# A change to a kernel

A Trainium2 kernel in raw Bass. Each change is traced through the code before it is run; then its result is given, and at the end why.

## The inputs

From the reference program:

~~~python
D_MODEL = 1024
BATCH = 1
SEQ = 512
DEPTH = 2
HEAD_DIM = 64
N_HEADS_MOBA = 8
N_HEADS_DIL = 8
N_HEADS_EVEN = N_HEADS_MOBA + N_HEADS_DIL
EVEN_WIDTH = N_HEADS_EVEN * HEAD_DIM
MOBA_BLOCK = 256
MOBA_TOPK = 3
MOBA_Q_CHUNK = 32
DIL_PAIRS = ((128, 1), (512, 4), (2048, 16))
N_HEADS_DIFF = 8
DIFF_HEAD_DIM = 64
DIFF_WIDTH = N_HEADS_DIFF * 2 * DIFF_HEAD_DIM
DIFF_Q_BLOCK = 128
DIFF_EPS = 1e-5
D_FF = 2816
CONV_WIDTH = 3
ROPE_THETA = 10000.0
NORM_EPS = 1e-6
N_EVEN = (DEPTH + 1) // 2
N_ODD = DEPTH // 2
f32 = jnp.float32
RET_HEADS = 4
RET_QK_DIM = 128
RET_V_DIM = 256
MLSTM_HEADS = 4
MLSTM_QK_DIM = 128
MLSTM_V_DIM = 256
CONV_WIDTH_2 = 4
CHUNK = 128
D_FF_2 = -(-8 * D_MODEL // (3 * 256)) * 256
ROPE_BASE = 10000.0
NORM_EPS_2 = 1e-5
DEEPNORM_ALPHA = (2 * DEPTH) ** 0.25
DEEPNORM_BETA = (8 * DEPTH) ** -0.25
RET_QK = RET_HEADS * RET_QK_DIM
RET_V = RET_HEADS * RET_V_DIM
ML_QK = MLSTM_HEADS * MLSTM_QK_DIM
ML_V = MLSTM_HEADS * MLSTM_V_DIM
def setup_inputs(seed=0):
    out = dict(first_inputs(seed))
    for name, value in second_inputs(seed + 1).items():
        if name != "x":
            out[name + "_2"] = value
    return out
def setup_inputs(seed=0):
    import zlib
    import numpy as np
    out = dict(_drawn_inputs(seed))
    spreads = {}
    factors = {'odd_lambda_q1': 3.726,
     'odd_lambda_k2': 8.0,
     'b_merge_2': 8.0,
     'conv_b_2': 8.0,
     'ret_norm_g_2': 36.179,
     'mlstm_norm_g_2': 34.876}
    for name, (base, spread) in spreads.items():
        noise = np.random.default_rng([zlib.crc32(name.encode()), seed]).standard_normal(out[name].shape)
        drawn = base * np.exp(spread * noise) if base else spread * noise
        out[name] = __import__('jax').numpy.asarray(drawn.astype(out[name].dtype))
    for name, factor in factors.items():
        out[name] = (out[name] * factor).astype(out[name].dtype)
    return out
~~~

## The kernel

This version passes the check below. Parts that the changes do not touch are left out, as marked.

~~~python
import math
from contextlib import ExitStack
import numpy as np
import concourse.bass as bass
from concourse import mybir
from concourse.alu_op_type import AluOpType as ALU
F32 = mybir.dt.float32
F32R = mybir.dt.float32r
BF16 = mybir.dt.bfloat16
ACT = mybir.ActivationFunctionType
AX_X = mybir.AxisListType.X
P = 128
S = 512
D = 1024
DT = D // P
TB = S // P
D_FF = 2816
FT = D_FF // P
# ... lines 19 to 22 left out
DEPTH = 2
ALPHA = (2 * DEPTH) ** 0.25
# ... lines 25 to 50 left out
    def fm(name, layer, k, c0, c1):
        for c in range(c0, c1, 256):
            for k0 in range(0, k // P, 4):
                out.append((name, layer, k0, min(4, k // P - k0), c, 256))
# ... lines 55 to 91 left out
RAW, HL = 3, 4
SUMSQ, SUM, SPREAD, SPARE = 4, 5, 6, 7
ON_POOL = 6
# ... lines 95 to 102 left out
        if flow not in self.sems:
# ... lines 104 to 107 left out
    def mark(self, flow, *keys, by=1):
        self.count[flow] = self.count.get(flow, 0) + by
        for key in keys:
            self.at[flow, key] = self.count[flow]
        return self.sem(flow), by
    def after(self, flow, key):
        value = self.at.get((flow, key), 0)
        assert value or not self.final, (flow, key)
        return self.sem(flow), value
class Counting:
    def matmul(self, *a, **k):
        return self
# ... lines 120 to 124 left out
        self.engine, self.passed = engine, {}
    def wait_ge(self, sem, value):
        if value > self.passed.get(sem.name, 0):
            self.passed[sem.name] = value
            self.engine.wait_ge(sem, value)
class Memory:
    def __init__(self, nc, banks):
        self.banks = banks
        self.bank = [banks[:, b * S:(b + 1) * S] for b in range(8)]
# ... lines 134 to 138 left out
        self.h_hi = at("h_hi", [P, DT, S], F32R, h)
        self.h_lo = at("h_lo", [P, DT, S], F32R, h + 16 * K)
# ... lines 141 to 143 left out
        self.scr = [at(f"scratch{i}", [P, S], F32, big + 88 * K + 2 * K * i) for i in range(4)]
# ... lines 145 to 152 left out
        self.ones = small("ones", P)
        self.eps = small("eps", 2)
        self.masks = small("masks_bf16", 6 * P, BF16)
        self.stats = small("stats", 256)
        self.scr += [small(f"scratch{4 + i}", S) for i in range(2)]
        self.r_bc = small("inverse_rms", S)
        self.tally = small("diagonals", S)
# ... lines 160 to 162 left out
        for st in "ed":
# ... lines 164 to 172 left out
        self.hid_hi = [at(f"hid_hi_{i}", [P, FT, S], F32R, big) for i in range(4)]
        self.hid_lo = [at(f"hid_lo_{i}", [P, FT, S], F32R, big + 44 * K) for i in range(4)]
# ... lines 175 to 191 left out
        self.mix_hi = two("mix_hi", [P, DT, S], F32R, 0)
        self.mix_lo = two("mix_lo", [P, DT, S], F32R, 16 * K)
    def p(self, name, i=0, n=1):
        return self.par[:, PARAMS[name][0] + i:PARAMS[name][0] + i + n]
    def mask_row(self, g, width):
        return self.scr[4 + g // (DT // 2)][:, S - width:S]
    def bank_pair(self, b, width):
        return self.banks[:, b * S:(b + 2) * S].rearrange("p (c s) -> p c s", c=2)[:, :, 0:width]
    def col_pair(self, m, what, i):
        return self.stats[:, 16 * (m % 8):16 * (m % 8) + 32].rearrange("p (c k) -> p c k", c=2)[:, :, 4 * what + i]
    def col(self, m, what, i=0, n=1):
        return self.stats[:, 16 * (m % 8) + 4 * what + i:16 * (m % 8) + 4 * what + i + n]
f32 = lambda ap: ap.bitcast(F32)
every_column = lambda column: column.to_broadcast([P, P])
table = lambda tables, name: tables[:, TABLES[name][0]:sum(TABLES[name])]
HEAD_BATCHES = {5: (0, 3), 8: (3, 6), 10: (6, 8)}
# ... lines 208 to 220 stand in the diff
    def tm(self, beside):
        for panel in range(2):
            for n in range(DT // 2):
                self.next_unit()
                if n == DT // 2 - 1:
                    yield panel
                next(beside, None)
        for _ in beside:
            pass
# ... lines 230 to 254 left out
def pe_program(e, fl, m):
    w = Once(e)
    mark, after, bank = fl.mark, fl.after, m.bank
    freed = [None] * 8
    at = {"unit": 0, "turn": 0}
    def bank_is_free(b):
        if freed[b]:
            w.wait_ge(*after(*freed[b]))
    def unit_is_split():
        u = at["unit"]
        at["unit"] += 1
# ... lines 266 to 272 stand in the diff
            f0 = tile0 + 2 * panel
            kt = 0
            while kt < k_tiles:
                u = unit_is_split()
# ... lines 277 to 282 stand in the diff
                    for step, (wt, a) in enumerate(((wh, hi), (wh, lo), (wl, hi))):
                        for j, b in enumerate(banks):
                            if kt == 0 and step == 0:
                                bank_is_free(b)
                            mm = e.matmul(bank[b][:, :], wt[:, k, j * P:(j + 1) * P], a[:, kt, :],
                                          start=kt == 0 and step == 0, stop=kt == k_tiles - 1 and step == 2)
                    kt += 1
                mm.then_inc(*mark("gemm", ("unit", u), *[("tile", st, f0 + j) for j in range(2) if kt == k_tiles]))
# ... lines 291 to 296 stand in the diff
                after_panel()
    def gemm_tm(st, hi, lo, ready, evacuated, beside):
        for panel in range(2):
            for kt0 in range(0, DT, 2):
                u = unit_is_split()
                wh = m.w_hi[u % HL][:, :].rearrange("p (k c) -> p k c", k=2)
                wl = m.w_lo[u % HL][:, :].rearrange("p (k c) -> p k c", k=2)
                for k in range(2):
                    kt = kt0 + k
                    w.wait_ge(*after(ready[0], (ready[2], kt)))
                    w.wait_ge(*after(ready[1], (ready[2], kt)))
                    for pair in ((0, 1), (2, 3)):
                        for step, (a, wt) in enumerate(((hi, wh), (lo, wh), (hi, wl))):
                            for t in pair:
                                if kt == 0 and step == 0:
                                    bank_is_free(t)
                                mm = e.matmul(bank[t][:, :], a[:, kt, t * P:(t + 1) * P], wt[:, k, :],
# ... lines 314 to 318 left out
                if kt != DT - 1:
                    mm.then_inc(*mark("gemm", ("unit", u)))
                next(beside, None)
        for _ in beside:
            pass
    def keep_clock(n):
        w.wait_ge(*after("masks", 0))
        bank_is_free(SPARE)
        for _ in range(n):
            e.matmul(bank[SPARE][:, :], m.ident_bf, m.causal_t_bf, start=True, stop=True)
    def sum_square(tile, first, last, *keys):
        w.wait_ge(*after("small_in", 2))
        bank_is_free(SUMSQ)
        for tb in range(TB):
# ... lines 333 to 338 stand in the diff
        for f in (6, 7):
            w.wait_ge(*after("squared", (st, f)))
            sum_square(m.scr[4 + f % 2], False, f == 7, (st, f))
        freed[SUMSQ] = ("root", st)
    def spread_columns(b, first):
        for tb in range(TB):
            mm = e.matmul(bank[b][:, tb * P:(tb + 1) * P], every_column(m.stats[:, first + tb:first + tb + 1]), m.ident[:, :],
                          start=tb == 0, stop=True, skip_group_check=True)
        return mm
    def spread_inverse(st):
        w.wait_ge(*after("r_col", st))
        bank_is_free(SPREAD)
        spread_columns(SPREAD, 208).then_inc(*mark("spread", st))
    def spread_for_products(st):
        spread_inverse(st)
        freed[SPREAD] = ("r_bc", st)
    def attention(st):
# ... lines 356 to 400 left out
        def head_squares(n):
# ... lines 402 to 405 left out
            for tb in range(TB):
                mm = e.matmul(bank[b][:, tb:tb + 1], m.scr[4 + n % 2][:, tb * P:(tb + 1) * P], m.ones[:, 0:1],
# ... lines 408 to 427 left out
        ready = ("h_hi", "h_lo", st)
        if st == "e":
            gemm_fm("eq", DT, DT, m.h_hi, m.h_lo, ready, lambda f: ("rope_t", ("eq", f)),
                    after_panel=lambda: (flush_squares(st), spread_for_products(st)))
        else:
            gemm_fm("dq", DT, DT, m.h_hi, m.h_lo, ready, lambda f: ("rope_t", ("dq", f)),
                    beside=lambda: flush_squares(st), after_panel=lambda: spread_for_products(st))
# ... lines 435 to 437 left out
        for what, g, i in attention_steps(st):
# ... lines 439 to 448 left out
            elif what == "finish_next":
                for _ in finishing:
                    pass
                finishing = finish_heads(g, i)
        return lambda: [None for _ in finishing]
    def ffn(tag, st, conv):
        ready = ("h_hi", "h_lo", st)
        for panel in range(FT // 2):
            first = conv and panel == 0
            gemm_fm("g" + tag, 2, DT, m.h_hi, m.h_lo, ready, lambda f: ("gate_in" if conv else "gate_act", (tag, f)), 2 * panel,
# ... lines 459 to 495 stand in the diff
        ready = ("h_hi", "h_lo", st)
        def products(kind, h, score_banks, prepare_banks):
            if kind == "m":
                b = prepare_banks[h % 2]
                w.wait_ge(*after("row_max", L))
                w.wait_ge(*after("tables_in", "select" + L))
                bank_is_free(b)
# ... lines 503 to 557 left out
        for kt in range(DT):
# ... lines 559 to 561 left out
        freed[GB] = ("row_z", L)
# ... lines 563 to 566 left out
        for tb in range(TB):
            e.transpose(bank[6][:, tb * 4:tb * 4 + 4], m.row[2][layer][R, tb * P:(tb + 1) * P], m.ident[R, R])
        w.wait_ge(*after("row_floor", L))
        for tb in range(TB):
            t1 = e.transpose(bank[6][:, 16 + tb * 4:20 + tb * 4], m.row[0][layer][R, tb * P:(tb + 1) * P], m.ident[R, R])
        t1.then_inc(*mark("row_columns", L))
        freed[6] = ("floor", L)
        gemm_tm("mv" + L, m.h_hi, m.h_lo, ready, lambda panel, t: ("v_act" if t % 2 else "v_dve", ("m" + L, panel, t)), begin("m"))
        finish("m")
        def gated(kind, name):
# ... lines 577 to 587 left out
            for panel in range(DT // 2):
                gemm_fm(name + L, 2, DT, m.h_hi, m.h_lo, ready, lambda f: ("out_gate", (kind + L, f)), 2 * panel)
# ... lines 590 to 592 left out
        gated("r", "rg")
        for panel in range(DT // 2):
            gemm_fm("ga" + L, 2, DT, m.h_hi, m.h_lo, ready, lambda f: ("merge_gate", ("r" + L, f)), 2 * panel)
            gemm_fm("pr" + L, 2, DT, m.z_hi[layer], m.z_lo[layer], ("z_hi", "z_lo", "r" + L), lambda f: ("merged_r", (L, f)), 2 * panel)
        gated("m", "mo")
# ... lines 598 to 604 stand in the diff
    assert at["unit"] == N_UNITS
def act_program(e, fl, m, x_in):
    w = Once(e)
    mark, after, bank, scr, stats = fl.mark, fl.after, m.bank, m.scr, m.stats
    at = {"unit": 0, "split": 0}
    def split_unit():
        u = at["split"]
        if u < N_UNITS:
            n = UNITS[u][3] * UNITS[u][5]
            w.wait_ge(*after(f"raw_landed{u % RAW}", u))
            if u >= HL:
                w.wait_ge(*after("gemm", ("unit", u - HL)))
            e.activation(m.w_hi[u % HL][:, 0:n], m.raw[u % RAW][:, 0:n], ACT.Copy).then_inc(*mark("w_hi", u))
# ... lines 618 to 622 left out
    walk = Panels(next_unit)
    def square(st, f):
        if f == 0:
            e.activation(m.tally[:, :], m.x[:, 0, :], ACT.Square).then_inc(*mark("squared", (st, 0)))
            return
        if f >= 3:
            w.wait_ge(*after("tally", (st, f - 2)))
        e.activation(scr[4 + f % 2][:, :], m.x[:, f, :], ACT.Square).then_inc(*mark("squared", (st, f)))
    def root(st, eps, summed):
        w.wait_ge(*after("sumsq", summed))
        e.activation(stats[:, 208:212], bank[SUMSQ][:, 0:TB], ACT.Sqrt, bias=m.eps[:, eps:eps + 1],
                     scale=1.0 / D).then_inc(*mark("root", st))
# ... lines 635 to 642 stand in the diff
                    e.activation(m.h_hi[:, f, :], m.x[:, f, :], ACT.Copy, scale=m.p(gain, f)).then_inc(*mark("h_hi", (st, f)))
            for f, _ in tiles:
                w.wait_ge(*after("x_new", (gemm, f)))
                square(st, f)
    def attention(st):
# ... lines 648 to 719 left out
        for _ in walk.fm(DT, DT):
# ... lines 721 to 725 left out
        for panel in walk.tm(early_scores()):
            for t in (1, 3):
                w.wait_ge(*after("gemm", ("tm", st + "v", panel, t)))
                e.activation(v[:, t, panel * 512:(panel + 1) * 512], bank[t][:, :], ACT.Copy,
                             scale=stats[:, 208 + t:209 + t]).then_inc(*mark("v_act", (st, panel, t)))
# ... lines 731 to 749 left out
        for f, _ in tiles:
            w.wait_ge(*after(made, (tag, f)))
            e.activation(m.hid_hi[int(tag)][:, f, :], scr[2 + f % 2][:, :], ACT.Copy).then_inc(*mark("hid_hi", (tag, f)))
    def conv_ffn(tag, st):
        def last_tap(f, channels, t):
            e.activation(scr[t][:, :], scr[4 + f % 2][:, :], ACT.Identity, bias=m.p("fconv_b" + tag, channels),
                         scale=m.p("fconv_w" + tag, 2 * 2 * FT + channels)).then_inc(*mark("last_tap", (tag, channels)))
# ... lines 757 to 765 left out
        for panel in range(FT // 2):
            first = panel == 0
# ... lines 768 to 771 left out
            for tiles in walk.fm(2, DT, 2 * panel):
                for f, _ in tiles:
                    w.wait_ge(*after("value_in", (tag, f)))
                    if f >= 2:
                        w.wait_ge(*after("hid_lo", (tag, f - 2)))
                    last_tap(f, FT + f, 2 + f % 2)
                hidden(tag, tiles, "hid")
    def ffn(tag):
        for panel in range(FT // 2):
            for tiles in walk.fm(2, DT, 2 * panel):
                for f, b in tiles:
                    w.wait_ge(*after("gemm", ("tile", "g" + tag, f)))
                    if f >= 2:
                        w.wait_ge(*after("value_in", (tag, f - 2)))
# ... lines 786 to 805 stand in the diff
            for j in range(2):
                c0 = (2 * panel + j) * width
                copy = e.activation(dst[:, t, c0:c0 + DV], bank[t][:, j * DV:(j + 1) * DV], ACT.Copy)
            copy.then_inc(*mark("v_act", (key, panel, t)))
    def outputs(kind, h):
        for tb in range(TB):
            c = h * TB + tb
            w.wait_ge(*after("outputs", (kind + L, h, tb)))
            e.activation(m.tm[kind][layer][:, tb, h * DV:(h + 1) * DV], bank[4 + tb][:, 0:DV],
                         ACT.Copy).then_inc(*mark("out_row", (kind + L, h, tb)))
            if kind == "m":
                e.activation(stats[:, 48 + c:49 + c], bank[4 + tb][:, DV:DV + 1],
                             ACT.Copy).then_inc(*mark("out_den", (kind + L, h, tb)))
    def gates(h, b):
# ... lines 820 to 823 left out
        for sb in range(TB):
            bias = stats[:, 64 + sb * NH2 + h:65 + sb * NH2 + h]
# ... lines 826 to 843 left out
        for panel in range(DT // 2):
            for tiles in walk.fm(2, DT, 2 * panel):
                for f, b in tiles:
                    w.wait_ge(*after("gemm", ("tile", ("rg" if kind == "r" else "mo") + L, f)))
# ... lines 848 to 855 left out
    def merge_gates(kind, panel):
        for tiles in walk.fm(2, DT, 2 * panel):
            for f, b in tiles:
                w.wait_ge(*after("gemm", ("tile", ("ga" if kind == "r" else "gb") + L, f)))
# ... lines 860 to 863 left out
                e.activation(scr[f % 2][:, :], bank[b][:, :], ACT.Sigmoid,
                             bias=m.p("b_merge" + L, (kind == "m") * DT + f)).then_inc(*mark("merge_gate", (kind + L, f)))
# ... lines 866 to 877 left out
    for n, st in enumerate("ed"):
        rest = attention(st)
# ... lines 880 to 886 left out
    for layer in range(DEPTH):
        L = str(layer)
        for tiles in walk.fm(DT, DT):
            for f, b in tiles:
                w.wait_ge(*after("gemm", ("tile", "qk" + L, f)))
# ... lines 892 to 895 left out
        for panel in walk.tm(iter(())):
# ... lines 897 to 900 left out
        e.activation(stats[:, 32:48], stats[:, 0:32].rearrange("p (c two) -> p c two", two=2)[:, :, 1], ACT.Sqrt,
                     bias=m.eps[:, 1:2]).then_inc(*mark("head_root", "r" + L))
        R = slice(0, NH2)
        z, _, a_row, _ = [t[layer] for t in m.row]
# ... lines 905 to 912 left out
        e.activation(tmp, tmp, ACT.Ln, bias=m.ones[R, 0:1]).then_inc(*mark("row_ln", L))
        for tiles in walk.fm(DT, DT):
            for f, b in tiles:
                w.wait_ge(*after("gemm", ("tile", "mqk" + L, f)))
# ... lines 917 to 919 left out
            for f, _ in tiles:
# ... lines 921 to 923 left out
                e.activation(scr[f % 2][:, :], scr[2 + f % 2][:, :], ACT.Identity, bias=m.p("mconv_b" + L, f),
                             scale=m.p("mconv_w" + L, 3 * DT + f)).then_inc(*mark("mqk_tap3", (L, f)))
# ... lines 926 to 931 left out
        for panel in walk.tm(early_gates()):
# ... lines 933 to 938 left out
        e.activation(stats[:, 32:48], stats[:, 32:48], ACT.Sqrt).then_inc(*mark("head_root", "m" + L))
        gated("r", ACT.Silu)
        for panel in range(DT // 2):
            merge_gates("r", panel)
            for _ in walk.fm(2, DT, 2 * panel):
                pass
        gated("m", ACT.Sigmoid)
        for panel in range(DT // 2):
            merge_gates("m", panel)
            for tiles in walk.fm(2, DT, 2 * panel):
# ... lines 949 to 959 stand in the diff
    at = {"unit": 0, "split": 0}
    swapped = []
    def split_unit():
        u = at["split"]
        if u < N_UNITS:
            n = UNITS[u][3] * UNITS[u][5]
            w.wait_ge(*after("w_hi", u))
            e.tensor_tensor(m.w_lo[u % HL][:, 0:n], m.raw[u % RAW][:, 0:n], f32(m.w_hi[u % HL][:, 0:n]),
                            ALU.subtract).then_inc(*mark("w_lo", u))
            at["split"] += 1
    def next_unit():
        while at["split"] < min(at["unit"] + HL, N_UNITS):
            split_unit()
        at["unit"] += 1
    walk = Panels(next_unit)
    def inverse_root(st):
# ... lines 976 to 990 stand in the diff
                               ALU.mult, ALU.subtract).then_inc(*mark("h_lo", (st, f)))
    def add_swapped():
        for key, f, dst, sin in swapped:
            sw = scr[2 + f % 2]
            w.wait_ge(*after(f"halves_swapped{f % 2}", (key, f)))
            e.tensor_tensor(sw[:, :], sw[:, :], sin, ALU.mult).then_inc(*mark("sin", (key, f)))
            w.wait_ge(*after("sin", (key, f)))
            e.tensor_tensor(dst, dst, sw[:, :], ALU.add).then_inc(*mark("roped", (key, f)))
# ... lines 999 to 1001 left out
        for f, _ in tiles:
# ... lines 1003 to 1006 left out
    def attention(st):
        q, k, v, prob, prob_t = m.q[st], m.k[st], m.v[st], m.prob[st], m.prob_t[st]
        results = 2 if st == "e" else 1
        def rope(key, dst, scale, beside, first):
            for tiles in walk.fm(DT, DT, beside=beside):
                if first:
                    first()
                    first = None
                for f, b in tiles:
                    w.wait_ge(*after("gemm", ("tile", key, f)))
# ... lines 1017 to 1145 left out
        for panel in walk.tm(early_scores()):
# ... lines 1147 to 1186 left out
            w.wait_ge(*after("gemm", ("tile", gemm + tag, f)))
# ... lines 1188 to 1194 left out
        for f, _ in tiles:
# ... lines 1196 to 1198 left out
    def conv_ffn(tag, st):
        for panel in range(FT // 2):
# ... lines 1201 to 1203 left out
            for tiles in walk.fm(2, DT, 2 * panel):
                scaled("value_in", tag, "v", st, tiles)
                taps(tag, tiles, FT, 2)
                for f, _ in tiles:
# ... lines 1208 to 1210 left out
                    e.tensor_tensor(t[:, :], t[:, :], scr[f % 2][:, :], ALU.mult).then_inc(*mark("hid", (tag, f)))
                hidden_low(tag, tiles)
    def ffn(tag):
        for panel in range(FT // 2):
            for _ in walk.fm(2, DT, 2 * panel):
                pass
            for tiles in walk.fm(2, DT, 2 * panel):
                for f, b in tiles:
                    w.wait_ge(*after("gemm", ("tile", "v" + tag, f)))
                    w.wait_ge(*after("gate_act", (tag, f)))
                    if f >= 2:
                        w.wait_ge(*after("hid_hi", (tag, f - 2)))
                        w.wait_ge(*after("hid_lo", (tag, f - 2)))
# ... lines 1224 to 1253 stand in the diff
            w.wait_ge(*after("gemm", ("tm", ("rv" if key == L else "mv") + L, panel, t)))
            for j in range(2):
                c0 = (2 * panel + j) * width
                copy = e.tensor_copy(dst[:, t, c0:c0 + DV], bank[t][:, j * DV:(j + 1) * DV])
            copy.then_inc(*mark("v_dve", (key, panel, t)))
    def products(kind, h, score_banks, prepare_banks):
        if kind == "m":
# ... lines 1261 to 1263 left out
            e.tensor_tensor(m.r_bc[:, :], bank[prepare_banks[h % 2]][:, :], m.causal_t_bf, ALU.add).then_inc(*mark("gate_mask", (L, h)))
# ... lines 1265 to 1300 left out
    def normalise_heads(kind):
# ... lines 1302 to 1304 left out
        for c in range(NH2 * TB):
            h, tb = c // TB, c % TB
# ... lines 1307 to 1337 left out
    def gated(kind):
        late = []
        def z_tiles():
            for f in late:
# ... lines 1342 to 1346 left out
                gain = m.p(("ret_g" if kind == "r" else "ml_g") + L, f)
# ... lines 1348 to 1354 left out
        for panel in range(DT // 2):
# ... lines 1356 to 1360 left out
        for _ in walk.fm(2, DT, 2 * panel):
            pass
        for tiles in walk.fm(2, DT, 2 * panel):
            for f, b in tiles:
                w.wait_ge(*after("gemm", ("tile", "pr" + L, f)))
# ... lines 1366 to 1368 left out
    def merge_mlstm(panel):
        for _ in walk.fm(2, DT, 2 * panel):
            pass
        for tiles in walk.fm(2, DT, 2 * panel):
            for f, b in tiles:
                w.wait_ge(*after("gemm", ("tile", "pm" + L, f)))
# ... lines 1375 to 1379 left out
            for f, _ in tiles:
                t = scr[2 + f % 2]
                w.wait_ge(*after("merged_m", (L, f)))
                e.tensor_tensor(t[:, :], t[:, :], m.y_ret[layer][:, f, :], ALU.add).then_inc(*mark("mix_sum", (L, f)))
            for f, _ in tiles:
                w.wait_ge(*after("mix_hi", (L, f)))
                e.tensor_tensor(m.mix_lo[layer][:, f, :], scr[2 + f % 2][:, :], f32(m.mix_hi[layer][:, f, :]),
                                ALU.subtract).then_inc(*mark("mix_lo", (L, f)))
# ... lines 1388 to 1391 left out
        low_part("e", f, "even_norm")
    w.wait_ge(*after("params_in", 0))
    w.wait_ge(*after("small_in", 2))
    w.wait_ge(*after("masks_in", 0))
# ... lines 1396 to 1404 stand in the diff
        if f < DT:
            w.wait_ge(*after("x_new", ("dn1", f)))
            e.scalar_tensor_tensor(m.x[:, f, :], m.x[:, f, :], m.p("final_norm", f), bank[SPREAD][:, :],
                                   ALU.mult, ALU.mult).then_inc(*mark("x_normed", ("r0", f)))
        if f:
            g = f - 1
            w.wait_ge(*after("h_hi", ("r0", g)))
            e.tensor_tensor(m.h_lo[:, g, :], m.x[:, g, :], f32(m.h_hi[:, g, :]), ALU.subtract).then_inc(*mark("h_lo", ("r0", g)))
    for layer in range(DEPTH):
        L = str(layer)
        rope = m.rope2[layer]
        turned = lambda f: (m.rq if f < NH2 else m.rk)[layer][:, f % NH2, :]
        for tiles in walk.fm(DT, DT):
            times_cos(L, tiles, turned, rope, "rope_copy")
        for panel in walk.tm(begin("r")):
# ... lines 1420 to 1423 left out
        for tiles in walk.fm(DT, DT):
# ... lines 1425 to 1429 left out
        for panel in walk.tm(begin("m")):
# ... lines 1431 to 1435 left out
        e.scalar_tensor_tensor(wide, den, -1.0, den, ALU.mult, ALU.max).then_inc(*mark("den_abs", L))
# ... lines 1437 to 1440 left out
        e.scalar_tensor_tensor(wide, den, 1e-5, den, ALU.mult, ALU.mult).then_inc(*mark("den_squared", L))
        w.wait_ge(*after("den_squared", L))
        e.tensor_tensor(stats[:, 32:48], stats[:, 0:32].rearrange("p (c two) -> p c two", two=2)[:, :, 1], wide,
                        ALU.add).then_inc(*mark("m_var", L))
        normalise_heads("m")
        gated("r")
        for panel in range(DT // 2):
            merge_ret(panel)
# ... lines 1449 to 1459 stand in the diff
    gains = PARAMS["subln"][0]
    def tally_squares(st):
        for f in range(1, ON_POOL):
            w.wait_ge(*after("squared", (st, f)))
# ... lines 1464 to 1482 stand in the diff
    e.dma_start(m.ident[:, :], table(tables, "ident")).then_inc(*mark("small_in", 1, by=16))
    e.dma_start(m.eps[:, :], table(tables, "eps")).then_inc(*mark("small_in", 2, by=16))
    for f in range(DT):
        w.wait_ge(*after(f"x_in{f}", 0))
    e.dma_start(m.masks_f32[:, :], table(tables, "masks")).then_inc(*mark("masks_in", 0, by=16))
    tally_squares("e")
    for n, st in enumerate("ed"):
        if n:
            w.wait_ge(*after("gemm", ("tile", "dn0", DT - 1)))
        e.dma_start(m.rope[st][:, :], table(tables, "rope64")).then_inc(*mark("tables_in", ("rope", st), by=16))
        if st == "e":
            w.wait_ge(*after("sumsq", ("e", 7)))
# ... lines 1495 to 1498 left out
        tally_squares("r0" if n else "d")
    for layer in range(DEPTH):
        L = str(layer)
        w.wait_ge(*after("gemm", ("tile", f"dn{1 + layer}", DT - 1)))
        e.dma_start(m.rope2[layer][:, :], table(tables, "rope128")).then_inc(*mark("tables_in", by=16))
        e.dma_start(m.decay[layer][:, :, :], table(tables, "decay")).then_inc(
# ... lines 1505 to 1514 stand in the diff
    at = {"unit": 0, "split": 3, "load": 0}
    def load_unit():
        u = at["load"]
        if u < N_UNITS:
            n = UNITS[u][3] * UNITS[u][5]
# ... lines 1520 to 1530 left out
    walk = Panels(next_unit)
    def swap(key, copied, half, before):
        for tiles in walk.fm(DT, DT):
            for f, _ in tiles:
# ... lines 1535 to 1540 left out
                for p0 in range(0, P, half):
                    p1 = p0 ^ half
                    d = e.dma_start(scr[2 + i][p0:p0 + half, :], scr[i][p1:p1 + half, :])
                    last = [(key, f)] if p0 + half == P else []
                    d.then_inc(*mark(f"halves_swapped{i}", *last, by=16))
    def through(tiles, k_tiles):
        for _ in walk.fm(tiles, k_tiles):
            pass
    for _ in range(2 * RAW):
        load_unit()
    for st in "ed":
        swap(st + "q", "rope_t", HD // 2, None)
        swap(st + "k", "rope_t", HD // 2, st + "q")
        for _ in walk.tm(iter(())):
# ... lines 1555 to 1558 left out
    for layer in range(DEPTH):
        swap(str(layer), "rope_copy", DK // 2, None)
        for _ in walk.tm(iter(())):
            pass
        through(DT, DT)
        for _ in walk.tm(iter(())):
            pass
        for _ in range(7):
# ... lines 1567 to 1573 left out
def build(nc, weights, params, tables, x_in, y_out):
    with ExitStack() as ctx:
        m = Memory(nc, ctx.enter_context(nc.psum_tensor("banks", [P, 8 * S], F32)))
        fl = Flows(lambda name: ctx.enter_context(nc.semaphore(name)))
# ... lines 1578 to 1587 left out
        for engine in (on_pe, on_act, on_dve, on_pool, on_sp):
# ... lines 1589 to 1636 left out
    for name, layer, k0, nk, c, w in weight_units():
# ... lines 1638 to 1643 left out
    tiles = lambda v: v.reshape(-1, P).T
    put("even_norm", tiles(a["even_norm"][0]))
    put("odd_norm", tiles(a["odd_norm"][0]))
# ... lines 1647 to 1650 left out
        L = str(l)
        put("ffn_norm" + L, tiles(a["ffn_norm"][l]))
# ... lines 1653 to 1675 left out
~~~

## The check

Each version is built for the chip and then run in the instruction-level simulator with its race detector on. The run must end, and the outputs must be finite and agree with the reference within bounds. A version can fail by a data race, a semaphore race, a deadlock, NaN or inf, wrong values, a read of memory that it has not written, or a refusal by the build. The simulator fills memory that was never written with NaN and refuses most reads of bytes that still belong to an earlier tile.

## Change 1, to the kernel above

~~~diff
--- before.py
+++ after.py
@@ -208,13 +208,16 @@
 class Panels:
     def __init__(self, next_unit):
         self.next_unit, self.turn = next_unit, 0
-    def fm(self, tiles, k_tiles, tile0=0, beside=None):
+    def fm(self, tiles, k_tiles, tile0=0, beside=None, in_third=None):
         for panel in range(tiles // 2):
             for _ in range(-(-k_tiles // 4)):
                 self.next_unit()
                 if beside:
                     beside()
                     beside = None
+                if in_third and panel == 2:
+                    in_third()
+                    in_third = None
             f, b = tile0 + 2 * panel, 2 * (self.turn % 2)
             self.turn += 1
             yield (f, b), (f + 1, b + 1)
@@ -266,7 +269,8 @@
         w.wait_ge(*after("w_hi", u))
         w.wait_ge(*after("w_lo", u))
         return u
-    def gemm_fm(st, tiles, k_tiles, hi, lo, ready, evacuated, tile0=0, beside=None, after_panel=None):
+    def gemm_fm(st, tiles, k_tiles, hi, lo, ready, evacuated, tile0=0, beside=None, after_panel=None,
+                in_third=None, split_end=False):
         for panel in range(tiles // 2):
             banks = [2 * (at["turn"] % 2), 2 * (at["turn"] % 2) + 1]
             at["turn"] += 1
@@ -277,6 +281,14 @@
                 nk = UNITS[u][3]
                 wh = m.w_hi[u % HL][:, 0:nk * 256].rearrange("p (k c) -> p k c", k=nk)
                 wl = m.w_lo[u % HL][:, 0:nk * 256].rearrange("p (k c) -> p k c", k=nk)
+                if split_end and panel == tiles // 2 - 1 and kt + nk == k_tiles:
+                    for j, b in enumerate(banks):
+                        for k in range(nk):
+                            for step, (wt, a) in enumerate(((wh, hi), (wh, lo), (wl, hi))):
+                                mm = e.matmul(bank[b][:, :], wt[:, k, j * P:(j + 1) * P], a[:, kt + k, :],
+                                              start=False, stop=k == nk - 1 and step == 2)
+                        mm.then_inc(*mark("gemm", ("tile", st, f0 + j), *[("unit", u)] * j))
+                    break
                 for k in range(nk):
                     w.wait_ge(*after(ready[0], (ready[2], kt)))
                     w.wait_ge(*after(ready[1], (ready[2], kt)))
@@ -291,6 +303,9 @@
                 if beside:
                     beside()
                     beside = None
+                if in_third and panel == 2:
+                    in_third()
+                    in_third = None
             for j, b in enumerate(banks):
                 freed[b] = evacuated(f0 + j)
             if after_panel and panel == 0:
@@ -333,6 +348,11 @@
             mm = e.matmul(bank[SUMSQ][:, tb:tb + 1], tile[:, tb * P:(tb + 1) * P], m.ones[:, 0:1],
                           start=first and tb == 0, stop=last, skip_group_check=True)
         mm.then_inc(*mark("sumsq", *keys))
+    def token_sums(b, tile, first, last):
+        for tb in range(TB):
+            mm = e.matmul(bank[b][:, tb:tb + 1], tile[:, tb * P:(tb + 1) * P], m.ones[:, 0:1],
+                          start=first and tb == 0, stop=last, skip_group_check=True)
+        return mm
     def flush_squares(st):
         w.wait_ge(*after("tally", (st, ON_POOL - 1)))
         sum_square(m.tally, True, False, (st, "tally"))
@@ -459,37 +479,47 @@
                     beside=(lambda: flush_squares(st)) if first else None,
                     after_panel=(lambda: spread_for_products(st)) if first else None)
             gemm_fm("v" + tag, 2, DT, m.h_hi, m.h_lo, ready, lambda f: ("value_in", (tag, f)), 2 * panel)
-        gemm_fm("dn" + tag, DT, FT, m.hid_hi[int(tag)], m.hid_lo[int(tag)], ("hid_hi", "hid_lo", tag), lambda f: ("x_new", ("dn" + tag, f)))
+        gemm_fm("dn" + tag, DT, FT, m.hid_hi[int(tag)], m.hid_lo[int(tag)], ("hid_hi", "hid_lo", tag), lambda f: ("x_new", ("dn" + tag, f)),
+                in_third=None if conv else lambda: centre("r" + str(int(tag) - 1), "dn" + tag), split_end=tag != "0")
+    def centre(st, gemm):
+        w.wait_ge(*after("tally", (gemm, 3)))
+        bank_is_free(SUM)
+        e.matmul(bank[SUM][:, :], m.ones[:, :], m.tally[:, :], start=True, stop=True).then_inc(*mark("x_sum", st))
+        freed[SUM] = ("centre", st)
     for layer, st in enumerate("ed"):
         rest = attention(st)
         gemm_fm(st + "o", DT, DT, m.o_hi[st], m.o_lo[st], ("o_hi", "o_lo", st), lambda f: ("x_new", (st + "o", f)), beside=rest)
         ffn(str(layer), f"f{layer}", True)
     flush_squares("r0")
-    keep_clock(9)
+    keep_clock(3)
     spread_inverse("r0")
     freed[SPREAD] = ("x_normed", ("r0", DT - 1))
-    keep_clock(12)
-    def layer_norm(st, last, clock_after):
-        w.wait_ge(*after("tally", (last, ON_POOL - 1)))
+    keep_clock(6)
+    def layer_norm(st, gemm, clock_after):
+        w.wait_ge(*after("sq_pool", (st, 5)))
+        bank_is_free(SUMSQ)
+        token_sums(SUMSQ, m.scr[0], True, False)
+        w.wait_ge(*after("tally", (gemm, 6)))
+        bank_is_free(SPREAD)
+        token_sums(SPREAD, m.tally, True, False)
+        w.wait_ge(*after("centred_sq", (st, 6)))
+        token_sums(SUMSQ, m.scr[1], False, False)
+        w.wait_ge(*after("x_new", (gemm, 7)))
+        token_sums(SPREAD, m.x[:, 7, :], False, True).then_inc(*mark("sumsq", (st, "sum")))
+        keep_clock(1)
+        w.wait_ge(*after("centred_sq", (st, 7)))
+        token_sums(SUMSQ, m.scr[2], False, True).then_inc(*mark("sumsq", (st, "squares")))
+        freed[SUMSQ] = ("var", st)
+        freed[SPREAD] = ("mean_sq", st)
+        w.wait_ge(*after("mean", st))
         bank_is_free(SUM)
-        e.matmul(bank[SUM][:, :], m.ones[:, :], m.tally[:, :], start=True, stop=False)
-        for f in (6, 7):
-            w.wait_ge(*after("x_new", (last, f)))
-            mm = e.matmul(bank[SUM][:, :], m.ones[:, :], m.x[:, f, :], start=False, stop=f == 7)
-        mm.then_inc(*mark("x_sum", st))
-        keep_clock(10)
-        squares = m.scr + [m.r_bc, m.tally]
-        for n, (f, flow) in enumerate(((3, "centred_sq"), (0, "sq_pool"), (4, "sq_dve"), (6, "sq_dve"))):
-            keep_clock(2)
-            w.wait_ge(*after(flow, (st, f)))
-            sum_square(squares[f], n == 0, n == 3, (st, f))
-        freed[SUM] = ("centred", (st, DT - 1))
-        freed[SUMSQ] = ("root", st)
-        keep_clock(9)
+        spread_columns(SUM, 212).then_inc(*mark("mean_row", st))
+        freed[SUM] = ("recentred", (st, 3))
+        keep_clock(2)
         spread_inverse(st)
         freed[SPREAD] = ("x_normed", (st, DT - 1))
         if clock_after:
-            keep_clock(12)
+            keep_clock(6)
     for layer in range(DEPTH):
         L = str(layer)
         st = "r" + L
@@ -598,7 +628,8 @@
         for panel in range(DT // 2):
             gemm_fm("gb" + L, 2, DT, m.h_hi, m.h_lo, ready, lambda f: ("merge_gate", ("m" + L, f)), 2 * panel)
             gemm_fm("pm" + L, 2, DT, m.z_hi[layer], m.z_lo[layer], ("z_hi", "z_lo", "m" + L), lambda f: ("merged_m", (L, f)), 2 * panel)
-        gemm_fm("wo" + L, DT, DT, m.mix_hi[layer], m.mix_lo[layer], ("mix_hi", "mix_lo", L), lambda f: ("x_new", ("wo" + L, f)))
+        gemm_fm("wo" + L, DT, DT, m.mix_hi[layer], m.mix_lo[layer], ("mix_hi", "mix_lo", L), lambda f: ("x_new", ("wo" + L, f)),
+                in_third=lambda: centre("u" + L, "wo" + L), split_end=True)
         layer_norm("u" + L, "wo" + L, True)
         ffn(str(2 + layer), "u" + L, False)
         layer_norm("r" + str(layer + 1), f"dn{2 + layer}", layer < DEPTH - 1)
@@ -635,8 +666,12 @@
     def copy_inverse(st):
         w.wait_ge(*after("spread", st))
         e.activation(m.r_bc[:, :], bank[SPREAD][:, :], ACT.Copy).then_inc(*mark("r_bc", st))
+    def load_root_table():
+        e.activation(stats[:, 248:249], m.ones[:, 0:1], ACT.Sqrt)
     def residual(gemm, st, k_tiles, gain, beside=None):
         for tiles in walk.fm(DT, k_tiles, beside=beside):
+            if not gain and tiles[0][0] == DT - 2:
+                load_root_table()
             if gain:
                 for f, _ in tiles:
                     w.wait_ge(*after("x_new", (gemm, f)))
@@ -786,20 +821,39 @@
                     e.activation(scr[f % 2][:, :], bank[b][:, :], ACT.Silu).then_inc(*mark("gate_act", (tag, f)))
             for tiles in walk.fm(2, DT, 2 * panel):
                 hidden(tag, tiles, "value_in")
-        for _ in walk.fm(DT, FT):
-            pass
-    def layer_norm(st, gain, shift, split):
-        squares = scr + [m.r_bc, m.tally]
+    def layer_norm(st, gemm, k_tiles, shift, split):
+        def centre():
+            load_root_table()
+            w.wait_ge(*after("x_sum", st))
+            e.activation(m.r_bc[:, :], bank[SUM][:, :], ACT.Copy, scale=-2.0 / D).then_inc(*mark("centre", st))
+        def centred_square(f, s):
+            e.activation(scr[s][:, :], m.x[:, f, :], ACT.Square).then_inc(*mark("centred_sq", (st, f)))
+        for tiles in walk.fm(DT, k_tiles, in_third=centre):
+            if tiles[0][0] == 4:
+                for f in range(4):
+                    w.wait_ge(*after("centred", (st, f)))
+                    centred_square(f, f)
+        for f in (4, 5):
+            w.wait_ge(*after("x_new", (gemm, f)))
+            centred_square(f, f)
+        for f in (6, 7):
+            w.wait_ge(*after("x_new", (gemm, f)))
+            w.wait_ge(*after("sq_pool", (st, f - 5)))
+            centred_square(f, f - 5)
+        w.wait_ge(*after("sumsq", (st, "sum")))
+        e.activation(stats[:, 212:216], bank[SPREAD][:, 0:TB], ACT.Copy, scale=-1.0 / D).then_inc(*mark("mean", st))
+        e.activation(stats[:, 216:220], bank[SPREAD][:, 0:TB], ACT.Square, scale=1.0 / D).then_inc(*mark("mean_sq", st))
+        w.wait_ge(*after("var", st))
+        e.activation(stats[:, 208:212], stats[:, 220:224], ACT.Sqrt, bias=m.eps[:, 1:2]).then_inc(*mark("root", st))
+        w.wait_ge(*after("mean_row", st))
+        e.activation(m.r_bc[:, :], bank[SUM][:, :], ACT.Copy).then_inc(*mark("mean_copy", st))
+        if split:
+            for f in range(DT):
+                w.wait_ge(*after("x_normed", (st, f)))
+                e.activation(m.h_hi[:, f, :], m.x[:, f, :], ACT.Identity, bias=m.p(shift, f)).then_inc(*mark("h_hi", (st, f)))
         for f in range(DT):
-            w.wait_ge(*after("centred", (st, f)))
-            e.activation(squares[f][:, :], m.x[:, f, :], ACT.Square).then_inc(*mark("centred_sq", (st, f)))
-        root(st, 1, (st, 6))
-        for f in range(DT):
-            w.wait_ge(*after("x_normed", (st, f)))
-            if split:
-                e.activation(m.h_hi[:, f, :], scr[f % 4][:, :], ACT.Identity,
-                             bias=m.p(shift, f)).then_inc(*mark("h_hi", (st, f)))
-            e.activation(m.x[:, f, :], scr[f % 4][:, :], ACT.Identity, bias=m.p(shift, f)).then_inc(*mark("x_shifted", (st, f)))
+            w.wait_ge(*after("h_lo" if split else "x_normed", (st, f)))
+            e.activation(m.x[:, f, :], m.x[:, f, :], ACT.Identity, bias=m.p(shift, f)).then_inc(*mark("x_shifted", (st, f)))
     def keep_odd(dst, key, panel, width):
         for t in (1, 3):
             w.wait_ge(*after("gemm", ("tm", ("rv" if key == L else "mv") + L, panel, t)))
@@ -949,11 +1003,9 @@
                 for f, _ in tiles:
                     w.wait_ge(*after("mix_sum", (L, f)))
                     e.activation(m.mix_hi[layer][:, f, :], scr[2 + f % 2][:, :], ACT.Copy).then_inc(*mark("mix_hi", (L, f)))
-        for _ in walk.fm(DT, DT):
-            pass
-        layer_norm("u" + L, "ln1_g" + L, "ln1_b" + L, True)
+        layer_norm("u" + L, "wo" + L, DT, "ln1_b" + L, True)
         ffn(str(2 + layer))
-        layer_norm("r" + str(layer + 1), "ln2_g" + L, "ln2_b" + L, layer < DEPTH - 1)
+        layer_norm("r" + str(layer + 1), f"dn{2 + layer}", FT, "ln2_b" + L, layer < DEPTH - 1)
 def dve_program(e, fl, m):
     w = Once(e)
     mark, after, bank, scr, stats = fl.mark, fl.after, m.bank, m.scr, m.stats
@@ -976,15 +1028,32 @@
         r_col = stats[:, 208:212]
         w.wait_ge(*after("root", st))
         e.reciprocal(r_col, r_col).then_inc(*mark("r_col", st))
-    def residual(gemm, st, k_tiles, scale, gain=None, beside=None):
+    def residual(gemm, st, k_tiles, gain=None, beside=None):
         for tiles in walk.fm(DT, k_tiles, beside=beside):
             for f, b in tiles:
                 w.wait_ge(*after("gemm", ("tile", gemm, f)))
-                e.scalar_tensor_tensor(m.x[:, f, :], m.x[:, f, :], scale, bank[b][:, :],
-                                       ALU.mult, ALU.add).then_inc(*mark("x_new", (gemm, f)))
+                e.tensor_tensor(m.x[:, f, :], m.x[:, f, :], bank[b][:, :], ALU.add).then_inc(*mark("x_new", (gemm, f)))
             if gain:
                 for f, _ in tiles:
                     low_part(st, f, gain)
+    def centred_residual(gemm, st, k_tiles):
+        def centre():
+            w.wait_ge(*after("centre", st))
+            for f in range(4):
+                w.wait_ge(*after("x_new", (gemm, f)))
+                e.tensor_tensor(m.x[:, f, :], m.x[:, f, :], m.r_bc[:, :], ALU.add).then_inc(*mark("centred", (st, f)))
+            for f in range(4, DT):
+                e.scalar_tensor_tensor(m.x[:, f, :], m.x[:, f, :], ALPHA, m.r_bc[:, :],
+                                       ALU.mult, ALU.add).then_inc(*mark("prepared", (st, f)))
+        for tiles in walk.fm(DT, k_tiles, in_third=centre):
+            for f, b in tiles:
+                w.wait_ge(*after("gemm", ("tile", gemm, f)))
+                if f < 4:
+                    e.scalar_tensor_tensor(m.x[:, f, :], m.x[:, f, :], ALPHA, bank[b][:, :],
+                                           ALU.mult, ALU.add).then_inc(*mark("x_new", (gemm, f)))
+                else:
+                    w.wait_ge(*after("prepared", (st, f)))
+                    e.tensor_tensor(m.x[:, f, :], m.x[:, f, :], bank[b][:, :], ALU.add).then_inc(*mark("x_new", (gemm, f)))
     def low_part(st, f, gain):
         w.wait_ge(*after("h_hi", (st, f)))
         e.scalar_tensor_tensor(m.h_lo[:, f, :], m.x[:, f, :], m.p(gain, f), f32(m.h_hi[:, f, :]),
@@ -1224,30 +1293,29 @@
                     e.tensor_tensor(scr[2 + f % 2][:, :], bank[b][:, :], scr[f % 2][:, :],
                                     ALU.mult).then_inc(*mark("value_in", (tag, f)))
                 hidden_low(tag, tiles)
-    def layer_norm(st, last, gain, shift, split):
-        squares = scr + [m.r_bc, m.tally]
-        w.wait_ge(*after("x_sum", st))
-        for f in range(DT):
-            w.wait_ge(*after("x_new", (last, f)))
-            e.scalar_tensor_tensor(m.x[:, f, :], bank[SUM][:, :], -1.0 / D, m.x[:, f, :],
-                                   ALU.mult, ALU.add).then_inc(*mark("centred", (st, f)))
-        for f in (4, 6):
-            w.wait_ge(*after("centred_sq", (st, f + 1)))
-            e.tensor_tensor(squares[f][:, :], squares[f][:, :], squares[f + 1][:, :], ALU.add).then_inc(*mark("sq_dve", (st, f)))
+    def layer_norm(st, gain, shift, split):
+        def recentre(f):
+            e.tensor_tensor(m.x[:, f, :], m.x[:, f, :], bank[SUM][:, :], ALU.add).then_inc(*mark("recentred", (st, f)))
+        w.wait_ge(*after("sumsq", (st, "squares")))
+        w.wait_ge(*after("mean_sq", st))
+        e.scalar_tensor_tensor(stats[:, 220:224], bank[SUMSQ][:, 0:TB], 1.0 / D, stats[:, 216:220],
+                               ALU.mult, ALU.subtract).then_inc(*mark("var", st))
         inverse_root(st)
+        w.wait_ge(*after("mean_row", st))
+        for f in (0, 1):
+            recentre(f)
         w.wait_ge(*after("spread", st))
         for f in range(DT + 1):
+            if f in (1, 2):
+                recentre(f + 1)
             if f < DT:
-                if f >= 4:
-                    w.wait_ge(*after("x_shifted", (st, f - 4)))
-                    if split:
-                        w.wait_ge(*after("h_lo", (st, f - 4)))
-                e.scalar_tensor_tensor(scr[f % 4][:, :], m.x[:, f, :], m.p(gain, f), bank[SPREAD][:, :],
+                w.wait_ge(*after("recentred" if f < 4 else "recentred_pool", (st, f)))
+                e.scalar_tensor_tensor(m.x[:, f, :], m.x[:, f, :], m.p(gain, f), bank[SPREAD][:, :],
                                        ALU.mult, ALU.mult).then_inc(*mark("x_normed", (st, f)))
             if f and split:
                 g = f - 1
                 w.wait_ge(*after("h_hi", (st, g)))
-                e.scalar_tensor_tensor(m.h_lo[:, g, :], scr[g % 4][:, :], m.p(shift, g), f32(m.h_hi[:, g, :]),
+                e.scalar_tensor_tensor(m.h_lo[:, g, :], m.x[:, g, :], m.p(shift, g), f32(m.h_hi[:, g, :]),
                                        ALU.add, ALU.subtract).then_inc(*mark("h_lo", (st, g)))
     def keep_even(dst, key, panel, width):
         for t in (0, 2):
@@ -1396,9 +1464,9 @@
     e.tensor_copy(m.masks[:, :], m.masks_f32[:, :]).then_inc(*mark("masks", 0))
     for n, st in enumerate("ed"):
         rest = attention(st)
-        residual(st + "o", f"f{n}", DT, 1.0, f"ffn_norm{n}", rest)
+        residual(st + "o", f"f{n}", DT, f"ffn_norm{n}", rest)
         conv_ffn(str(n), f"f{n}")
-        residual(f"dn{n}", "r0" if n else "d", FT, 1.0, None if n else "odd_norm")
+        residual(f"dn{n}", "r0" if n else "d", FT, None if n else "odd_norm")
     inverse_root("r0")
     w.wait_ge(*after("spread", "r0"))
     for f in range(DT + 1):
@@ -1449,11 +1517,11 @@
         gated("m")
         for panel in range(DT // 2):
             merge_mlstm(panel)
-        residual("wo" + L, "u" + L, DT, ALPHA)
-        layer_norm("u" + L, "wo" + L, "ln1_g" + L, "ln1_b" + L, True)
+        centred_residual("wo" + L, "u" + L, DT)
+        layer_norm("u" + L, "ln1_g" + L, "ln1_b" + L, True)
         ffn(str(2 + layer))
-        residual(f"dn{2 + layer}", "r" + str(layer + 1), FT, ALPHA)
-        layer_norm("r" + str(layer + 1), f"dn{2 + layer}", "ln2_g" + L, "ln2_b" + L, layer < DEPTH - 1)
+        centred_residual(f"dn{2 + layer}", "r" + str(layer + 1), FT)
+        layer_norm("r" + str(layer + 1), "ln2_g" + L, "ln2_b" + L, layer < DEPTH - 1)
 def pool_program(e, fl, m, params, tables):
     w = Once(e)
     mark, after, scr = fl.mark, fl.after, m.scr
@@ -1464,19 +1532,31 @@
             if f > 1:
                 w.wait_ge(*after("tally", (st, f - 1)))
             e.tensor_tensor(m.tally[:, :], m.tally[:, :], scr[4 + f % 2][:, :], ALU.add).then_inc(*mark("tally", (st, f)))
-    def tally_x(last):
-        for f in range(1, ON_POOL):
-            w.wait_ge(*after("x_new", (last, f)))
+    def layer_norm(st, gemm):
+        for f in (1, 2, 3):
+            w.wait_ge(*after("x_new", (gemm, f)))
             if f > 1:
-                w.wait_ge(*after("tally", (last, f - 1)))
+                w.wait_ge(*after("tally", (gemm, f - 1)))
             e.tensor_tensor(m.tally[:, :], m.x[:, 0, :] if f == 1 else m.tally[:, :], m.x[:, f, :],
-                            ALU.add).then_inc(*mark("tally", (last, f)))
-    def add_squares(st):
-        for f in (1, 2):
+                            ALU.add).then_inc(*mark("tally", (gemm, f)))
+        def add_square(f):
             w.wait_ge(*after("centred_sq", (st, f)))
             if f > 1:
-                w.wait_ge(*after("sq_pool", (st, "first")))
-            e.tensor_tensor(scr[0][:, :], scr[0][:, :], scr[f][:, :], ALU.add).then_inc(*mark("sq_pool", (st, "first" if f == 1 else 0)))
+                w.wait_ge(*after("sq_pool", (st, f - 1)))
+            e.tensor_tensor(scr[0][:, :], scr[0][:, :], scr[f][:, :], ALU.add).then_inc(*mark("sq_pool", (st, f)))
+        for f in (1, 2, 3):
+            add_square(f)
+        w.wait_ge(*after("x_sum", st))
+        w.wait_ge(*after("x_new", (gemm, 5)))
+        e.tensor_tensor(m.tally[:, :], m.x[:, 4, :], m.x[:, 5, :], ALU.add).then_inc(*mark("tally", (gemm, 5)))
+        for f in (4, 5):
+            add_square(f)
+        w.wait_ge(*after("x_new", (gemm, 6)))
+        w.wait_ge(*after("tally", (gemm, 5)))
+        e.tensor_tensor(m.tally[:, :], m.tally[:, :], m.x[:, 6, :], ALU.add).then_inc(*mark("tally", (gemm, 6)))
+        w.wait_ge(*after("mean_copy", st))
+        for f in range(4, DT):
+            e.tensor_tensor(m.x[:, f, :], m.x[:, f, :], m.r_bc[:, :], ALU.add).then_inc(*mark("recentred_pool", (st, f)))
     e.dma_start(m.par[:, 0:gains], params[:, 0:gains]).then_inc(*mark("gains_in", 0, by=16))
     e.dma_start(m.par[:, gains:], params[:, gains:]).then_inc(*mark("params_in", 0, by=16))
     e.dma_start(m.ones[:, :], table(tables, "ones")).then_inc(*mark("small_in", 0, by=16))
@@ -1505,10 +1585,8 @@
             *mark("tables_in", ("rope", L), ("decay", L), by=16))
         w.wait_ge(*after("headnorm", ("r" + L, NH2 * TB - 1)))
         e.dma_start(m.select, table(tables, "select")[0:NH2, :]).then_inc(*mark("tables_in", "select" + L, by=16))
-        tally_x("wo" + L)
-        add_squares("u" + L)
-        tally_x(f"dn{2 + layer}")
-        add_squares("r" + str(layer + 1))
+        layer_norm("u" + L, "wo" + L)
+        layer_norm("r" + str(layer + 1), f"dn{2 + layer}")
 def sp_program(e, fl, m, weights, y_out):
     w = Once(e)
     mark, after, scr = fl.mark, fl.after, m.scr
~~~

### Trace

1. The hunks, in order.
 - `Panels.fm` and `gemm_fm` gain `in_third`, run after the first unit of panel 2. `gemm_fm` gains `split_end`, which finishes the last unit bank by bank.
 - PE gains `token_sums` and `centre` (bank SUM=5) and a new `layer_norm` using SUMSQ=4, SPREAD=6 and SUM=5. Clock counts shrink.
 - ACT gains `load_root_table` (stats 248), centring into `r_bc`, squares into scr 0..5, and stats 212:224.
 - DVE gains `centred_residual`, `var`, `recentre` and in-place `x_normed`. `residual` loses its scale argument.
 - Pool's two helpers become `layer_norm`, with partial sums in `tally`, sums in scr[0], and re-centring of x[4..7].
 - New flows: centre, prepared, mean, mean_sq, mean_copy, mean_row, var, recentred, recentred_pool. `sq_dve` goes.

2. Split end: does the path skip waits or a start flag? With `k_tiles` 8 the last unit has kt=4, nk=4; with 22 it has kt=20, nk=2. So `start=False` follows an earlier start in the same panel. The skipped `ready` waits were passed in panel 0 for all kt, since the branch needs panel 3. Bank j=0 increments "gemm" with its tile key only. Bank j=1 adds `[("unit", u)] * j`, so the weight slot is released after the last matmul. The `break` skips `beside` and `in_third`, which have already run. Closed.

3. Could `in_third` deadlock? Take "wo" with relative units 0..7. At the first unit of panel 2, DVE has issued x_new 0..3 and splits up to unit 7, which needs gemm unit 3. It then waits on "centre". ACT's centre waits on x_sum. PE's unit 4 needs halves split earlier and banks freed by x_new 0 and 1; PE then waits on `("tally", (gemm, 3))`, which Pool makes from x_new 1..3. None of these needs DVE's later work. For FT the third panel begins at unit 12 and the same chain holds. PE's keys "r1" with dn2 and "r2" with dn3 match ACT's `"r" + str(layer + 1)`.

4. Is the arithmetic still a layer norm? The tally of tiles 0..3 sums 512 features, and scale -2.0/1024 gives minus their mean c. Tiles 0..3 become x+c; tiles 4..7 become ALPHA*x+c before the bank is added. The first half therefore sums to about zero, and the full sum is that of tiles 4..7, which `tally` (4+5+6) plus x[7] supplies. ACT stores -sum/D and (sum/D)^2; DVE stores sumsq/D minus that square. The root adds eps and the reciprocal follows. `spread_columns(SUM, 212)` lays out -mean per token, and x plus it is centred. Closed.

5. Are all squares counted once? ACT writes squares 0..5 to scr 0..5, and Pool folds 1..5 into scr[0], each fold waiting on the previous one. Square 6 reuses scr[1] after `sq_pool` 1; square 7 reuses scr[2] after `sq_pool` 2. PE sums scr[0] after `sq_pool` 5, then scr[1] and scr[2] after their `centred_sq`. Only the first call starts bank 4. Banks 4 and 6 are distinct, so neither start clears the other's bits.

6. In-place x. DVE's "centred" overwrites x[0..3] only after centre, x_sum and tally 3, so Pool's reads are over. The second `tally` write waits on x_sum, so PE's read is over. Recentring follows mean_row, which follows ACT's squares and PE's sums. `x_normed` f=2 waits on recentred 2, issued at loop trip f=1; f=3 waits on recentred 3, issued at trip 2; f=7 waits on recentred_pool. With split, `h_hi` reads x before the shift, `h_lo` reads it next, and `x_shifted` waits on `h_lo`. The last norm waits on `x_normed`. Closed.

7. `r_bc` and stats. `mean_copy` overwrites `r_bc` after all centred and prepared reads, since x_new 7 comes between. Stats 216:220 is read by `var` behind mean_sq; 220:224 is read by ACT behind var. Column 248 has one writer, and no printed line reads it. Other users of columns 212 to 224 and 248 would be in left-out lines. Operands are legal: Pool touches SBUF only, and each DVE instruction takes one PSUM tensor.

8. Bank release. `freed[SPREAD]` is mean_sq, ACT's last read, so `spread_inverse` is safe. `freed[SUM]` is ("recentred", 3), although ACT also reads SUM for `mean_copy`. The next PE write of SUM comes after h_hi, which ACT issues after `mean_copy`. No overwrite arises.

9. Two readers of SUM: what orders them? ACT runs `w.wait_ge(*after("mean_row", st))` and then `e.activation(m.r_bc[:, :], bank[SUM][:, :], ACT.Copy)`. DVE runs `w.wait_ge(*after("mean_row", st))` and then `recentre(0)` and `recentre(1)`, each reading `bank[SUM][:, :]`. Both read all 128 partitions and 512 columns of bank 5.
 ACT's last wait before its read is var, then mean_row; it has just issued root. DVE's last is root, then its reciprocal, then mean_row. DVE does not wait on mean_copy before recentre 0, and ACT does not wait on recentred. DVE needs mean_copy only through recentred_pool, at x_normed 4. After root both engines are released within one short reciprocal on [128,4], while ACT's copy runs 512 columns. The overlap is the expected schedule, not a rare one.

10. Does read against read matter? The Trainium skill's PSUM page says ScalarE and VectorE reading the same bank and quadrant at once raise a collision, reads against reads included, and that columns do not separate them. Its rule is to guard PSUM by bank and quadrant. The old norm had only DVE reading SUM; the new one adds ACT beside it. This suspicion stays open as a fault.

11. Weighing. Arithmetic, slots, waits and deadlock close. The fault left is the unordered ACT and DVE access to bank 5, met first in norm "u0" and again in each norm. The residual doubt is whether the detector counts two reads of one bank. The forecast is a PSUM bank conflict, reported as a race.

Verdict before the run: it fails with a data race (chance of passing: 42 in 100).

### Result

The version failed with a data race.

~~~text
PsumBankConflict: PSUM bank conflict (core 0): Activation READ(banks) and the earlier DVE READ(banks) both use PSUM bank 5, partitions 0-31, and nothing orders them: the earlier instruction is DVE instruction #1546 and engine Activation is only synchronized with DVE instructions through #1543.
Prior Instruction I-8460 : DVE TensorTensor out=[dt.float32@x_resid_49_set+512:[[4096, 128], [1, 512]]] in=[dt.float32@x_resid_49_set+512:[[4096, 128], [1, 512]], dt.float32@banks_set+2560:[[4096, 128], [1, 512]]] op=AluOpType.add  update:S[recentred]++1
Current Instruction I-4159 : ACT Activation wait:S[mean_row]>=1 out=[dt.float32@inverse_rms_75_set:[[512, 128], [1, 512]]] in=[dt.float32@banks_set+2560:[[4096, 128], [1, 512]], 0, 1, 0] func=ActivationFunctionType.Copy  update:S[mean_copy]++1
~~~

## Trying a fix

Step 9 found this fault. DVE #1546 is `recentre(1)`, reading `banks_set+2560`, which is bank 5. ACT's `mean_copy` is synchronized only through #1543, the `var` instruction; reciprocal and both recentres follow it. DVE must wait for `mean_copy`; `recentred` 3 then frees both readers.

~~~diff
--- before.py
+++ after.py
@@ -1302,5 +1302,5 @@
                                ALU.mult, ALU.subtract).then_inc(*mark("var", st))
         inverse_root(st)
-        w.wait_ge(*after("mean_row", st))
+        w.wait_ge(*after("mean_copy", st))
         for f in (0, 1):
             recentre(f)
~~~

ACT reads bank 5 only after `mean_row`, so DVE's wait on `mean_copy` orders the PE write, the ACT read and all four recentres. ACT's copy needs only `var`, issued earlier by DVE, and PE's row, so no cycle appears. Bank 4 has one reader and bank 6 passes from ACT through PE to DVE. The run stopped at norm "u0", so a later conflict in left-out users of scratch, columns or banks remains the main risk. Chance of passing: 83 in 100.

The patched version passed the check.

The run confirms that DVE's wait on `mean_copy` removes the reported conflict and that no other fault shows in the check; the patched version was not run on a chip. The patch cures the fault: both reads remain and now have an order. It gives up only the overlap of ACT's copy with DVE's first recentres. The printed lines show no second place where two engines read one bank unordered.

## Why change 1 failed

The deciding rule is the one on the Trainium skill's PSUM page: two engines on one bank and quadrant collide, reads against reads included. A wait of both readers on one producer orders neither against the other. Before the change DVE alone read SUM in the norm, so this pair did not exist.

A chip would be harmed where the reads overlap: the page measured the collision error for a ScalarE read with a VectorE read, with colliding readers mostly getting wrong data. This kernel on a chip: not run.

The trace in hindsight. Step 9 decided it, and step 10 supplies the rule. The result settles the doubt in step 11, "whether the detector counts two reads of one bank": it does. Step 7's doubt about left-out users of columns 212 to 224 and 248 is not settled by the failure alone; the patched version keeps those columns and passed. Step 8 covers the release `("recentred", 3)` for later PE writes by way of h_hi; in the patched version that release follows `mean_copy` directly through DVE's wait. One sentence of step 9 is false: "DVE needs mean_copy only through recentred_pool, at x_normed 4" overlooks that with split DVE waits on `h_hi` of tile 0 at trip f=1, and ACT issues that after `mean_copy`. The step's conclusion stands, because `recentre` of tiles 0, 1 and 2 comes before that wait.

To carry over. When a change adds a second engine's read of a PSUM bank in the same 32-partition quadrant, check that a wait, or a chain of waits, orders the two readers, even if both wait on the same producer and neither writes.
